# A change to a kernel

A Trainium2 kernel in raw Bass. Each change is traced through the code before it is run; then its result is given, and at the end why.

## The inputs

From the reference program:

~~~python
D_MODEL = 1024
BATCH = 1
SEQ = 1024
DEPTH = 1
DEC_BATCH = 8
DEC_SEQ = 1
PAST_LEN = 4096
PAGE_SIZE = 128
R_HEADS = 8
R_HEAD = 64
D_R = R_HEADS * R_HEAD
W_LORA = 64
A_LORA = 64
D_SHIFT = 3 * D_R + W_LORA + A_LORA
RWKV_SPLITS = (D_R, 2 * D_R, 3 * D_R, 3 * D_R + W_LORA)
RWKV_GN_EPS = 64e-5
N_HEADS = 8
N_KV = 2
HEAD_DIM = 64
D_N = N_HEADS * HEAD_DIM
D_KV = N_KV * HEAD_DIM
CMP_LEN = 32
CMP_STRIDE = 16
CMP_RATIO = CMP_LEN // CMP_STRIDE
SEL_BLOCK = 64
SEL_RATIO = SEL_BLOCK // CMP_STRIDE
N_SELECT = 16
WINDOW = 512
Q_BLOCK = 128
N_BRANCH = 3
P_DIM = 256
NORM_EPS = 1e-6
IN_SIZES = (D_SHIFT, D_R, D_N, D_KV, D_KV, D_KV, D_KV, D_KV, D_KV, N_BRANCH * N_HEADS, D_N, 2 * D_MODEL)
IN_SPLITS = tuple(int(c) for c in np.cumsum(IN_SIZES)[:-1])
D_IN = sum(IN_SIZES)
kernel_name = 'hybrid_rwkv7_nsa_decode_step'
~~~

The reference program's inputs, by name, type and shape:

~~~text
x_prompt: float32 [1, 1024, 1024]
x_sample: float32 [8, 1, 1024]
cache_k_cmp: float32 [1, 320, 128, 2, 64]
cache_v_cmp: float32 [1, 320, 128, 2, 64]
cache_k_sel: float32 [1, 320, 128, 2, 64]
cache_v_sel: float32 [1, 320, 128, 2, 64]
cache_k_win: float32 [1, 8, 512, 2, 64]
cache_v_win: float32 [1, 8, 512, 2, 64]
state_wkv: float32 [1, 8, 8, 64, 64]
state_shift: float32 [1, 8, 1664]
page_table: int32 [8, 32]
p_prompt: float32 [1, 1, 1024, 256]
p_sample: float32 [1, 8, 1, 256]
norm_g: float32 [1, 1024]
w_in: float32 [1, 1024, 6040]
rwkv_mu: float32 [1, 1664]
rwkv_w0: float32 [1, 512]
rwkv_wB: float32 [1, 64, 512]
rwkv_a0: float32 [1, 512]
rwkv_aB: float32 [1, 64, 512]
rwkv_k_k: float32 [1, 512]
rwkv_k_a: float32 [1, 512]
rwkv_r_k: float32 [1, 8, 64]
rwkv_ln_w: float32 [1, 512]
rwkv_ln_b: float32 [1, 512]
cmp_w1: float32 [1, 2, 2, 16, 64, 64]
cmp_b1: float32 [1, 2, 64]
cmp_w2: float32 [1, 2, 64, 64]
proj_r: float32 [1, 512, 1024]
proj_n: float32 [1, 512, 1024]
w_out: float32 [1, 1024, 1024]
w_pe: float32 [1, 256, 1024]
pe_norm_g: float32 [1, 1024]
w_pg: float32 [1, 1024, 1024]
final_norm_g: float32 [1024]
~~~

## The kernel

This version passes the check below. Parts that the changes do not touch are left out, as marked.

~~~python
from contextlib import ExitStack
import concourse.bass as bass
from concourse import mybir
F32 = mybir.dt.float32
I32 = mybir.dt.int32
ALU = mybir.AluOpType
ACT = mybir.ActivationFunctionType
AX = mybir.AxisListType
P = 128
D = 1024
KC = D // P
NP = 1024
NB = 8
NT = NP // P
TT = NP + NB
CG = TT // 3
HD = 64
DR = 512
NPAIR = DR // P
ZT = (3 * DR + 128) // P
# ... lines 21 to 25 left out
OFF_MGR = OFF_ZGN + DR
# ... lines 27 to 29 left out
NORM_EPS = 1e-6
GN_EPS = 64e-5
KAPPA = 0.6065306597126334
V_NG, V_MU, V_W0, V_A0, V_KK, V_KA, V_RK, V_LW, V_LB, V_B1 = 0, 8, 21, 25, 29, 33, 37, 41, 45, 49
NV = 51
# ... lines 35 to 38 left out
        self.eng, self.sem, self.n = eng, sem, 0
# ... lines 40 to 44 left out
class Stage(ExitStack):
# ... lines 46 to 48 left out
    def sem(self, name):
        self.sems.append(self.nc.alloc_semaphore(name))
        return self.sems[-1]
# ... lines 52 to 57 left out
class Stores:
    def __init__(self, sem):
        self.sem, self.n = sem, 0
    def __call__(self, dma):
        self.n += 1
        dma.then_inc(self.sem, 16)
    def wait(self, eng):
        eng.wait_ge(self.sem, 16 * self.n)
def bc(ap, axis, n):
    a = ap.unsqueeze(axis)
# ... lines 68 to 208 stand in the diff
        return ctx.enter_context(nc.sbuf_tensor(name, shape, F32))
    S, T = sb("s_state", [NR, HD, HD]), sb("s_term", [NR, HD, HD])
    vt = sb("s_vec_t", [4 * NB, 6, P])
    v = sb("s_vec", [NR, 6, HD])
    lw, lb = sb("s_lw", [NR, HD]), sb("s_lb", [NR, HD])
    sa, out, dup = sb("s_sa", [NR, HD]), sb("s_out", [NR, HD]), sb("s_dup", [NR, 2, HD])
    mean, var, sq = sb("s_mean", [NR, 1]), sb("s_var", [NR, 1]), sb("s_sq", [NR, HD])
    in_s, vt_ps, vt_o, v_out, v_in, od, sqd, root, dps, dupd, dvd = (ctx.sem(n) for n in (
        "in_state", "sv_turned", "sv_copied", "sv_stored", "sv_loaded", "rs_order", "rs_sq", "rs_root", "rs_turned",
        "rs_dup", "rs_dve"))
# ... lines 219 to 221 left out
    def load(sp):
        sp.dma_start(S[:], x.state_wkv[0].rearrange("b h i j -> (b h) i j")).then_inc(in_s, 16)
        for b in range(NB):
            for dst, src in ((lw, x.rwkv_ln_w), (lb, x.rwkv_ln_b)):
                sp.dma_start(dst[b * 8:(b + 1) * 8, :], src[0].rearrange("(h n) -> h n", n=HD)).then_inc(in_s, 16)
    def turn(pe):
        for a in range(6):
            last = nc.tensor.transpose(k.ps[0:4 * NB, 4 + a // 4, (a % 4) * P:(a % 4 + 1) * P],
                                       k.svT[:, a, :, :].rearrange("p b q -> p (b q)"), k.ident[:])
        last.then_inc(vt_ps, 1)
    def copy(act):
        act.wait_ge(vt_ps, 1)
        nc.scalar.activation(vt[:, 0:4, :], k.ps[0:4 * NB, 4, :].rearrange("p (a n) -> p a n", n=P), ACT.Copy).then_inc(vt_o, 1)
        nc.scalar.activation(vt[:, 4:6, :], k.ps[0:4 * NB, 5, 0:256].rearrange("p (a n) -> p a n", n=P), ACT.Copy).then_inc(vt_o, 1)
# ... lines 236 to 240 left out
    def compute(dve):
        order = Order(dve, od)
# ... lines 243 to 266 left out
        order(nc.vector.scalar_tensor_tensor(out=out[:], in0=out[:], scalar=var[:, 0:1], in1=lw[:], op0=ALU.mult,
                                             op1=ALU.mult))
# ... lines 269 to 271 left out
        for q in range(2):
            h = slice(q * HD, (q + 1) * HD)
            src = k.ps[h, 6, 0:NR].rearrange("p (b t q) -> p q t b", b=NB, q=2)
            order(nc.vector.tensor_tensor(k.bon_s[h], src[:, q], k.bon_s[h], ALU.add))
        order(nc.vector.tensor_tensor(k.zgr[:, :, NP:TT], k.bon_s[:], k.zgr[:, :, NP:TT], ALU.mult))
    def root_(act):
        act.wait_ge(sqd, 1)
        nc.scalar.activation(var[:], var[:], ACT.Sqrt).then_inc(root, 1)
    def turn_back(pe):
        pe.wait_ge(dupd, 2)
        nc.tensor.transpose(k.ps[:, 6, 0:NR], dup[:].rearrange("p a n -> p (a n)"), k.ident[0:NR, 0:NR]).then_inc(dps, 1)
# ... lines 283 to 285 left out
    one.load, one.turn, one.copy, one.spread, one.compute = load, turn, copy, spread, compute
    one.root, one.turn_back, one.store = root_, turn_back, store
    return one
def project_tokens(nc, k, x, o):
    half, quarter = KVW // 2, KVW // 4
    with Stage(nc) as ctx:
        w = ctx.enter_context(nc.sbuf_tensor("w_kv", [P, KC, KVW], F32))
        in_w = [ctx.sem(f"in_wkv{c}") for c in range(KC)]
        summed = ctx.sem("kv_summed")
        out_a = ctx.sem("kv_by_act")
        in_cw, in_dist = ctx.sem("in_cmp_w"), ctx.sem("in_dist")
        one = sample_step(nc, k, x, o, ctx)
        block = ctx.enter_context(nc.Block())
        @block.sync
        def _(sp):
            one.load(sp)
            for c in range(KC):
                sp.dma_start(w[:, c, :], x.w_in[0, c * P:(c + 1) * P, OFF_KV:OFF_KV + KVW]).then_inc(in_w[c], 16)
# ... lines 304 to 309 left out
            sp.wait_ge(out_a, 2 * NT + 4)
            flat = "a t g d -> (a t) (g d)"
            for n, dst in enumerate((o.pk_cmp, o.pv_cmp, o.pk_sel, o.pv_sel, o.pk_win, o.pv_win)):
                lo = 0 if n < 4 else NT // 2
# ... lines 314 to 325 left out
        def _(pe):
            one.turn(pe)
            for i in range(NT):
                for h in range(2):
                    u = 2 * i + h
                    if u >= 4:
                        pe.wait_ge(out_a, u - 3)
                    for c in range(KC):
                        if i == 0 and h == 0:
                            pe.wait_ge(in_w[c], 16)
                        last = nc.tensor.matmul(k.ps[:, u % 4, 0:half], k.xnT[:, c, i * P:(i + 1) * P],
                                                w[:, c, h * half:(h + 1) * half], start=(c == 0), stop=(c == KC - 1))
                    last.then_inc(summed, 1)
# ... lines 339 to 342 left out
            last.then_inc(summed, 1)
            one.turn_back(pe)
        @block.scalar
        def _(act):
            one.copy(act)
            for u in range(2 * NT):
                i, h = u // 2, u % 2
                act.wait_ge(summed, u + 1)
                nc.scalar.activation(k.kvtok[:, i, h * half:(h + 1) * half], k.ps[:, u % 4, 0:half], ACT.Copy).then_inc(out_a, 1)
            act.wait_ge(summed, 2 * NT + 1)
            for t in range(4):
                nc.scalar.activation(k.kvtok[0:NB, NT, t * quarter:(t + 1) * quarter], k.ps[32 * t:32 * t + NB, 7, 0:quarter],
                                     ACT.Copy).then_inc(out_a, 1)
            one.root(act)
        @block.vector
        def _(dve):
            one.compute(dve)
# ... lines 360 to 394 left out
    return {n: np.ascontiguousarray(a, dtype=np.float32) for n, a in t.items()}
def load_tables(nc, k, x, names):
    with Stage(nc) as ctx:
        in_tab = ctx.sem(f"in_tables_{names[0]}")
        block = ctx.enter_context(nc.Block())
        @block.sync
        def _(sp):
            for n in names:
                sp.dma_start(k.tab[n][:], x.tab[n]).then_inc(in_tab, 16)
# ... lines 404 to 420 stand in the diff
        saved, last_t, last_o = ctx.sem("z_saved"), ctx.sem("z_last_turned"), ctx.sem("z_last_copied")
# ... lines 422 to 456 stand in the diff
                    last.then_inc(st_t, 1)
            pe.wait_ge(saved, ZT)
            for t in range(ZT):
                last = nc.tensor.transpose(k.ps[0:NB + 1, t // 4, (t % 4) * P:(t % 4 + 1) * P], zlast[:, t, :],
                                           k.ident[:])
# ... lines 462 to 474 stand in the diff
                nc.scalar.activation(last_rows[:, b * 512:b * 512 + n], k.ps[0:NB + 1, b, 0:n],
                                     ACT.Copy).then_inc(last_o, 1)
# ... lines 477 to 495 stand in the diff
                dve.wait_ge(saved, t + 1)
                dve.wait_ge(diffed, 3 * t + 3)
                nc.vector.scalar_tensor_tensor(out=k.zT[:, t, :], in0=d[:, t % ring, :],
                                               scalar=k.vec[:, V_MU + t:V_MU + t + 1], in1=k.zT[:, t, :],
                                               op0=ALU.mult, op1=ALU.add).then_inc(mixed, 1)
LEVELS = (2, 4, 8, 16, 32)
NU = 2 * NPAIR
HT = NP // 2
SIDE_TILES = 3 * NPAIR
# ... lines 505 to 519 left out
def rwkv_prompt(nc, k, x, o):
    with Stage(nc) as ctx:
        w, s = Named(), Named()
        def sb(name, shape):
            return ctx.enter_context(nc.sbuf_tensor(name, shape, F32))
# ... lines 525 to 532 left out
        w.xc, w.sq = sb("rw_xc", [P, HT]), sb("rw_sq", [P, HT])
# ... lines 534 to 546 left out
        (s.l, s.u, s.gk, s.ta, s.tv, s.tb, s.tk, s.y, s.t, s.x, s.wq, s.mn, s.mnr, s.step, s.o, s.st, s.side) = (
            ctx.sem(f"rw_{n}_ps") for n in ("l", "u", "gk", "ta", "tv", "tb", "tk", "y", "t", "x", "wq", "mn", "mnr", "step", "o",
                                            "state", "side"))
        (s.sgw, s.sga, s.ksqd, s.eid, s.end, s.endsd, s.exd, s.sqd, s.rnroot, s.rsroot) = (ctx.sem(f"rw_{n}_done") for n in (
            "sig_w", "sig_a", "k_squared", "ei", "en", "ends", "ex", "o_squared", "k_root", "o_root"))
        (s.a_out, s.v_out, s.b_out, s.k_out, s.y_out, s.xt_out, s.wq_out, s.o_out, s.side_out) = (
            ctx.sem(f"rw_{n}_out") for n in ("a", "v", "b", "k", "y", "xt", "wq", "o", "side"))
# ... lines 554 to 556 left out
        (s.lm, s.xu, s.gbr, s.x0, s.gka, s.t_out, s.x_out, s.mnr_out, s.s_out, s.st_out) = (
            ctx.sem(f"rw_{n}_out") for n in ("lm", "xu", "gbr", "x0", "gk", "t1", "x", "mnr", "s", "st"))
# ... lines 559 to 561 left out
        block = ctx.enter_context(nc.Block())
# ... lines 563 to 572 left out
        def col(n, m):
# ... lines 574 to 860 left out
        def _(act):
            copied = [0]
            def side_copies(m, slot):
                for g in range(copied[0], side_at(m, slot + 1) // KC):
# ... lines 865 to 872 left out
                    nc.scalar.activation(k.zT[:, 4 * t + p, c * CG:(c + 1) * CG], k.ps[:, SIDE_BANKS[g % 2], 0:CG],
                                         ACT.Identity if t == 2 else ACT.Silu,
                                         scale=k.tab["q_scale"][:, p:p + 1] if t == 2 else 1.0).then_inc(s.side_out, 1)
# ... lines 876 to 916 left out
            def turned(dst, bank):
# ... lines 918 to 1250 left out
def turn_rows(nc, k):
    slots = (0, 1, 2, 4)
    with Stage(nc) as ctx:
        turned, out_a, out_v, gated = ctx.sem("rows_turned"), ctx.sem("rows_by_act"), ctx.sem("rows_by_dve"), ctx.sem("gates")
        block = ctx.enter_context(nc.Block())
# ... lines 1256 to 1270 left out
        def _(act):
            for u in range(0, 8, 2):
                act.wait_ge(turned, u + 1)
                nc.scalar.activation(k.kT[:, u // 2, 0:512], k.ps[:, u % 4, :], ACT.Copy).then_inc(out_a, 1)
            nc.scalar.activation(k.gates[:], k.kvtok[:, 0:NT, 6 * P:KVW], ACT.Sigmoid).then_inc(gated, 1)
            nc.scalar.activation(k.gate_s[:], k.kvtok[0:NB, NT, 6 * P:KVW], ACT.Sigmoid).then_inc(gated, 1)
            nc.scalar.activation(k.row_s[:], k.kvtok[0:NB, NT, 0:6 * P], ACT.Copy).then_inc(gated, 1)
        @block.vector
        def _(dve):
            for u in range(1, 8, 2):
                dve.wait_ge(turned, u + 1)
                nc.vector.tensor_copy(k.kT[:, u // 2, 512:1024], k.ps[:, u % 4, :]).then_inc(out_v, 1)
            dve.wait_ge(turned, 9)
            nc.vector.tensor_copy(k.rowT_s[:], k.ps[:, 4, 0:4 * NB].rearrange("p (a b) -> p a b", b=NB)).then_inc(out_v, 1)
            nc.vector.tensor_tensor(k.q_s[:], k.qT[:, :, NP:TT], bc(k.tab["q_unscale"][:], 2, NB), ALU.mult).then_inc(out_v, 1)
            dve.wait_ge(gated, 1)
            nc.vector.tensor_scalar(k.gates[:, 0, 0:8], k.gates[:, 0, 0:8], k.tab["seen"][:, 0:1], None, ALU.mult).then_inc(out_v, 1)
# ... lines 1288 to 1299 left out
def compress_prompt(nc, k, x):
    nch = NP // 16
    with Stage(nc) as ctx:
        w1, w2 = k.cw1, k.cw2
        first = ctx.enter_context(nc.sbuf_tensor("p_first", [HD, 2, 2, NCMP], F32))
        hid = ctx.enter_context(nc.sbuf_tensor("p_hid", [HD, 2, 2, NCMP], F32))
        conv, fd, hd_, sd, outp, od = (ctx.sem(n) for n in (
            "cmp_conv", "cmp_first", "cmp_hidden", "cmp_silu", "cmp_out_ps", "cmp_out"))
        block = ctx.enter_context(nc.Block())
# ... lines 1309 to 1326 left out
        def _(act):
            act.wait_ge(conv, 1)
            for kv in range(2):
                nc.scalar.activation(first[:, kv, :, :], k.ps[0:HD, 0:2, kv * nch:kv * nch + NCMP], ACT.Identity,
                                     bias=k.vec[0:HD, V_B1 + kv:V_B1 + kv + 1]).then_inc(fd, 1)
            act.wait_ge(hd_, 2)
            nc.scalar.activation(hid[:], hid[:], ACT.Silu).then_inc(sd, 1)
            act.wait_ge(outp, 1)
            nc.scalar.activation(k.kcT[:], k.ps[:, 2, 0:NCMP], ACT.Copy).then_inc(od, 1)
            nc.scalar.activation(k.vc[:], k.ps[0:NCMP, 3, 0:P], ACT.Copy).then_inc(od, 1)
        @block.vector
        def _(dve):
            dve.wait_ge(fd, 2)
            for kv in range(2):
                nc.vector.tensor_tensor(hid[:, kv, :, :], k.ps[HD:P, 0:2, kv * nch + 1:(kv + 1) * nch],
                                        first[:, kv, :, :], ALU.add).then_inc(hd_, 1)
W_SEL, W_WIN, W_CMP = NP, 640, 120
# ... lines 1344 to 1381 left out
        self.place, self.freed, live, at = {}, {}, [], 0
# ... lines 1383 to 1416 left out
def attend_prompt(nc, k, x):
    plan = PromptPlan()
    NPT = AT_SLOTS
    with Stage(nc) as ctx:
        def sb(name, shape):
            return ctx.enter_context(nc.sbuf_tensor(name, shape, F32))
# ... lines 1423 to 1429 left out
        block = ctx.enter_context(nc.Block())
# ... lines 1431 to 1446 left out
        def _(sp):
            k.stores.wait(sp)
# ... lines 1449 to 1528 left out
        def _(dve):
# ... lines 1530 to 1561 left out
            for kind, u in plan.events:
# ... lines 1563 to 1567 left out
                elif kind == "T" and u % 2 == 1:
                    to, src = copied(u)
# ... lines 1570 to 1582 left out
        def _(pool):
            for n in range(plan.N):
                j, i = n // NT, AT_ORDER[n % NT]
                pool.wait_ge(coef, n + 1)
                for br in (1, 2, 0):
                    for g in range(2):
                        at, gate = column(n, br, g), 8 * br + 4 * g + j
                        every = region(n, br, g, 0, plan.width(n, br))
                        nc.gpsimd.tensor_scalar(every, every, ls[:, at:at + 1], k.gates[:, i, gate:gate + 1], ALU.mult,
                                                ALU.mult).then_inc(scaled, 1)
# ... lines 1593 to 1598 left out
def compress_sample(nc, k, x):
    ring, units = 4, [(b, kv) for b in range(NB) for kv in range(2)]
    with Stage(nc) as ctx:
        def sb(name, shape, dt=F32):
            return ctx.enter_context(nc.sbuf_tensor(name, shape, dt))
# ... lines 1604 to 1612 left out
        prep, pt_ps, ix_ps, idx_ok, qz, tr, ta, tv, conv, fd, hd, sd, w2p, w2o, scd, sco = (ctx.sem(n) for n in (
            "sc_prep", "pages_turned", "pages_spread", "idx_ready", "q_spread", "c_turned", "c_by_act", "c_by_dve",
            "c_conv", "c_first", "c_hidden", "c_silu", "c_w2", "c_w2_out", "c_scored", "c_scores_out"))
        block = ctx.enter_context(nc.Block())
        rows = [c[0].rearrange("n (q j) g d -> (n q) (j g d)", j=16) for c in (x.cache_k_cmp, x.cache_v_cmp)]
        @block.sync
        def _(sp):
            sp.dma_start(pt_i[:], x.page_table).then_inc(in_pt, 16)
# ... lines 1621 to 1635 left out
        def _(pe):
# ... lines 1637 to 1644 left out
            def turn(v):
# ... lines 1646 to 1701 left out
        def _(act):
            for v in range(-1, len(units) + 1):
# ... lines 1704 to 1712 left out
                if 0 <= v < len(units):
# ... lines 1714 to 1717 left out
                    nc.scalar.activation(first[:, v % 2], k.ps[0:HD, 4:6, 0:255], ACT.Identity,
                                         bias=k.vec[0:HD, V_B1 + kv:V_B1 + kv + 1]).then_inc(fd, 1)
# ... lines 1720 to 1766 left out
def column_softmax(nc, k, name, s, extra=None):
    m, C = s.shape[0], s.shape[1]
    e = NB if extra is not None else 0
    with Stage(nc) as ctx:
# ... lines 1771 to 1774 left out
        lowd, turned, spread, dgd, shifted, expd, sums, od = (ctx.sem(f"{name}_{n}") for n in (
            "low_done", "low_turned", "low_spread", "diag_done", "shifted", "exped", "sums_ps", "order"))
        block = ctx.enter_context(nc.Block())
# ... lines 1778 to 1794 left out
        def _(act):
            act.wait_ge(shifted, 1)
            nc.scalar.activation(s, s, ACT.Exp, scale=-1.0).then_inc(expd, 1)
            if e:
                act.wait_ge(shifted, 2)
                nc.scalar.activation(extra, extra, ACT.Exp, scale=-1.0).then_inc(expd, 1)
# ... lines 1801 to 1817 left out
class MergeGates:
    def __init__(self, nc, k, x, ctx, name, first, last, banks, place=None):
        self.nc, self.k, self.first, self.banks, self.total = nc, k, first, banks, 3 * (last - first)
        self.w = place if place is not None else ctx.enter_context(nc.sbuf_tensor(f"w_{name}", [P, 2, KC, P], F32))
        self.in_w = [ctx.sem(f"in_w_{name}{n}") for n in range(2)]
        self.summed, self.copied = ctx.sem(f"{name}_summed"), ctx.sem(f"{name}_sigmoid")
        self.rows = x.w_in[0].rearrange("(c p) n -> p c n", p=P)
    def load(self, sp):
        for n in range(self.total // 3):
            if n >= 2:
                sp.wait_ge(self.summed, 3 * (n - 1))
            lo = OFF_MGR + (self.first + n) * P
# ... lines 1830 to 1849 left out
MG_SELECT, MG_SCORE = 2, 6
def select_blocks(nc, k, x):
    NBG, NBLK = 2 * NB, 64
    with Stage(nc) as ctx:
        def sb(name, shape):
            return ctx.enter_context(nc.sbuf_tensor(name, shape, F32))
# ... lines 1856 to 1863 left out
        block = ctx.enter_context(nc.Block())
        mg = MergeGates(nc, k, x, ctx, "mg_select", 0, MG_SELECT, (0, 1, 2, 7))
        @block.sync
        def _(sp):
            sp.dma_start(tie[:], x.tab["tie_mask"]).then_inc(in_t, 16)
            mg.load(sp)
        @block.scalar
        def _(act):
            mg.copies(act, 0, mg.total)
# ... lines 1873 to 1921 left out
def score_sample(nc, k, x):
    ring, NBG = 4, 2 * NB
    with Stage(nc) as ctx:
# ... lines 1925 to 1931 left out
        block = ctx.enter_context(nc.Block())
        k_rows, v_rows = (c[0].rearrange("n (q r) g d -> (n q) (r g d)", r=8) for c in (x.cache_k_sel, x.cache_v_sel))
        steps = [("win", b) for b in range(NB)] + [("sel", n) for n in range(NBG)]
        place = k.mT[:, MG_SCORE:KC, :].rearrange("p a t -> p (a t)")[:, 0:2 * D].rearrange("p (r c n) -> p r c n", r=2, n=P)
# ... lines 1936 to 1939 left out
        def _(sp):
            sp.dma_start(kw[:], x.cache_k_win[0].rearrange("b (p r) g d -> p b (r g d)", r=4)).then_inc(in_kw, 16)
            sp.dma_start(k.vw[:], x.cache_v_win[0].rearrange("b (p r) g d -> p b (r g d)", r=4)).then_inc(in_vw, 16)
            mg.load(sp)
            sp.wait_ge(in_vw, 16)
        @block.gpsimd
        def _(pool):
            def gather(dst, src, n, sem):
                pool.indirect_dma_start(out=dst, out_offset=None, in_=src,
                                        in_offset=bass.IndirectOffsetOnAxis(ap=k.sel_idx[:, n:n + 1], axis=0)).then_inc(sem, 16)
            for n in range(NBG):
                if n >= ring:
                    pool.wait_ge(tr, NB + 2 * (n - ring + 1))
                gather(kt[:, n % ring, :], k_rows, n, in_k[n % ring])
            for n in range(VRING):
                gather(k.vs[:, n, :], v_rows, n, in_v)
            pool.wait_ge(in_v, 16 * VRING)
# ... lines 1957 to 2059 left out
        block = ctx.enter_context(nc.Block())
# ... lines 2061 to 2063 left out
        def _(sp):
            mg.load(sp)
        @block.scalar
        def _(act):
            mg.copies(act, 0, mg.total)
        @block.gpsimd
        def _(pool):
            for n in range(VRING, 2 * NB):
                pool.wait_ge(used, n - VRING + 1)
                pool.indirect_dma_start(out=k.vs[:, n % VRING, :], out_offset=None, in_=v_rows,
                                        in_offset=bass.IndirectOffsetOnAxis(ap=k.sel_idx[:, n:n + 1], axis=0)
                                        ).then_inc(in_v[n % VRING], 16)
# ... lines 2076 to 2117 left out
def merge_branches(nc, k, x):
    ring = 2
    with Stage(nc) as ctx:
# ... lines 2121 to 2124 left out
        in_w = [ctx.sem(f"in_wm{n}") for n in range(ring)]
        in_wo = ctx.sem("in_w_out")
        summed, sigd, termed, added = (ctx.sem(n) for n in ("m_summed", "m_sig", "m_terms", "m_added"))
        block = ctx.enter_context(nc.Block())
# ... lines 2129 to 2163 left out
        def _(act):
            for u in range(3 * KC):
                act.wait_ge(summed, u + 1)
                if u >= 2:
                    act.wait_ge(termed, 2 * (u - 1))
                nc.scalar.activation(sg[:, u % 2], k.ps[:, 4 * (u % 2) + 1, 0:CG], ACT.Sigmoid).then_inc(sigd, 1)
        @block.vector
        def _(dve):
            for u in range(3 * KC):
                dve.wait_ge(sigd, u + 1)
                if u >= 2:
                    dve.wait_ge(added, u - 1)
                gates = (k.mT[:, u // 3, u % 3 * CG:(u % 3 + 1) * CG], sg[:, u % 2, :])
                for n in range(2):
                    nc.vector.tensor_tensor(tt[:, u % 2, n, :], k.ps[:, 4 * (u % 2) + 2 + n, 0:CG], gates[n],
                                            ALU.mult).then_inc(termed, 1)
        @block.gpsimd
        def _(pool):
            for u in range(3 * KC):
                f, g = u // 3, u % 3
                pool.wait_ge(termed, 2 * (u + 1))
                nc.gpsimd.tensor_tensor(k.mT[:, f, g * CG:(g + 1) * CG], tt[:, u % 2, 0, :], tt[:, u % 2, 1, :],
                                        ALU.add).then_inc(added, 1)
def finish_tokens(nc, k, x, o):
    T = NT + 1
    with Stage(nc) as ctx:
        def sb(name, shape):
            return ctx.enter_context(nc.sbuf_tensor(name, shape, F32))
# ... lines 2192 to 2198 left out
        in_x = [ctx.sem(f"in_xr{n}") for n in range(2)]
# ... lines 2200 to 2204 left out
        block = ctx.enter_context(nc.Block())
        def rows(i):
# ... lines 2207 to 2212 left out
        def _(sp):
# ... lines 2214 to 2221 left out
            for i in range(T):
                if i >= 2:
                    sp.wait_ge(y0, i - 1)
                src = x.x_sample[:, 0, :] if i == NT else x.x_prompt[0, i * P:(i + 1) * P, :]
# ... lines 2226 to 2288 left out
        def _(act):
            for v in range(T):
# ... lines 2291 to 2294 left out
                nc.scalar.activation(hT[:, :, 0:m], k.ps[:, 2:4, :].rearrange("p b (c n) -> p (b c) n", n=P)[:, :, 0:m],
                                     ACT.Copy).then_inc(ht_out, 1)
# ... lines 2297 to 2299 left out
                nc.scalar.activation(junk[0:m], k.ps[0:m, 6:8, :].rearrange("p b n -> p (b n)"), ACT.Square,
                                     accum_out=ms[0:m, 0, v:v + 1]).then_inc(e_sq, 1)
                act.wait_ge(var, 2 * v + 1)
                nc.scalar.activation(ms[0:m, 0, v:v + 1], ms[0:m, 0, v:v + 1], ACT.Sqrt).then_inc(root, 1)
# ... lines 2304 to 2309 left out
                nc.scalar.activation(junk[0:m], y[0:m, v % 2, :], ACT.Square, accum_out=ms[0:m, 1, v:v + 1]).then_inc(y_sq, 1)
                act.wait_ge(var, 2 * v + 2)
                nc.scalar.activation(ms[0:m, 1, v:v + 1], ms[0:m, 1, v:v + 1], ACT.Sqrt).then_inc(root, 1)
        @block.gpsimd
        def _(pool):
            pool.wait_ge(in_g, 48)
            for v in range(T):
                m = rows(v)
                pool.wait_ge(gat, v + 1)
                nc.gpsimd.tensor_tensor(y[0:m, v % 2, :], y[0:m, v % 2, :], gpe[0:m], ALU.mult).then_inc(ge, 1)
                pool.wait_ge(ge, v + 1)
                nc.gpsimd.tensor_tensor(y[0:m, v % 2, :], y[0:m, v % 2, :], h[0:m, v % 2, :], ALU.add).then_inc(y0, 1)
        @block.vector
        def _(dve):
            def rstd(n, v):
                m = rows(v)
                a = ms[0:m, n, v:v + 1]
                nc.vector.tensor_scalar(a, a, 1.0 / D, NORM_EPS, ALU.mult, ALU.add).then_inc(var, 1)
                dve.wait_ge(root, 2 * v + n + 1)
                nc.vector.reciprocal(a, a).then_inc(rs, 1)
                dve.wait_ge(rs, 2 * v + n + 1)
                return a
            def summed(i):
                m = rows(i)
                dve.wait_ge(h_ps, i + 1)
                dve.wait_ge(in_x[i % 2], 16 * (i // 2 + 1))
# ... lines 2336 to 2343 left out
            nc.vector.tensor_copy(pT[:, :, NP:TT], k.ps[:, 4, 0:2 * NB].rearrange("p (a b) -> p a b", b=NB)).then_inc(p_o, 1)
# ... lines 2345 to 2360 left out
def hybrid_trunk(nc, tables, ins, outs):
    x, o = Named(), Named()
    x.tab = tables
    (x.x_prompt, x.x_sample, x.cache_k_cmp, x.cache_v_cmp, x.cache_k_sel, x.cache_v_sel, x.cache_k_win,
     x.cache_v_win, x.state_wkv, x.state_shift, x.page_table, x.p_prompt, x.p_sample, x.norm_g, x.w_in,
     x.rwkv_mu, x.rwkv_w0, x.rwkv_wB, x.rwkv_a0, x.rwkv_aB, x.rwkv_k_k, x.rwkv_k_a, x.rwkv_r_k,
     x.rwkv_ln_w, x.rwkv_ln_b, x.cmp_w1, x.cmp_b1, x.cmp_w2, x.proj_r, x.proj_n, x.w_out, x.w_pe,
# ... lines 2368 to 2370 left out
    with ExitStack() as ctx:
        k = Named()
        k.tab = {}
        def sb(name, shape, dt=F32):
            return ctx.enter_context(nc.sbuf_tensor(name, shape, dt))
        k.stores = Stores(ctx.enter_context(nc.semaphore("stored")))
        k.y_stored = [ctx.enter_context(nc.semaphore(f"y_stored{n}")) for n in range(2)]
        k.ps = ctx.enter_context(nc.psum_tensor("ps", [P, 8, 512], F32))
        k.ident = sb("ident", [P, P])
        k.ones = sb("ones", [P, P])
        k.bdones = sb("bdones", [P, P])
        k.bd64 = sb("bd64", [P, P])
        k.bdrk = sb("bdrk", [P, NPAIR, P])
        k.vec = sb("vec", [P, NV])
        k.omka = sb("omka", [P, NPAIR])
        early = ctx.enter_context(ExitStack())
        def sb(name, shape):
# ... lines 2388 to 2395 stand in the diff
        zT = k.zT = sb("zT", [P, ZT, TT])
        k.tab["seen"], k.tab["q_unscale"] = sb("seen", [P, 1]), sb("q_unscale", [P, NPAIR])
        k.zgr, k.zgn, k.qT = zT[:, 0:4, :], zT[:, 4:8, :], zT[:, 8:12, :]
# ... lines 2399 to 2405 stand in the diff
        k.rowT_s = sb("rowT_s", [P, 4, NB])
        k.q_s = sb("q_s", [P, NPAIR, NB])
        cmp_w = ExitStack()
        k.cw1 = cmp_w.enter_context(nc.sbuf_tensor("cmp_w1", [P, 2, 16, 2, HD], F32, side="right"))
        k.cw2 = cmp_w.enter_context(nc.sbuf_tensor("cmp_w2", [HD, 2, HD], F32, side="right"))
        with ExitStack() as pr:
            def psb(name, shape):
                return pr.enter_context(nc.sbuf_tensor(name, shape, F32))
            k.kvtok = psb("kvtok", [P, NT + 1, KVW])
            k.dist_sel, k.dist_near = zT[:, 12, 0:W_SEL], psb("dist_near", [P, W_WIN + W_CMP])
            project_tokens(nc, k, x, o)
            k.kT = psb("kT", [P, 4, NP])
# ... lines 2418 to 2423 left out
        with ExitStack() as sa:
            def ssb(name, shape, dt=F32):
                return sa.enter_context(nc.sbuf_tensor(name, shape, dt))
            tables = ("page_of", "mod8", "cmp_bias", "dup8", "slot_no", "block_pos", "slot_of", "own_row", "win_bias",
                      "sel_bias")
            for n in tables:
                k.tab[n] = ssb(n, list(x.tab[n].shape))
# ... lines 2431 to 2440 left out
            k.mT = ctx.enter_context(nc.sbuf_tensor("mT", [P, KC, TT], F32, side="right"))
# ... lines 2442 to 2476 left out
    for name, shape in _OUTS:
# ... lines 2478 to 2484 left out
~~~

## The check

Each version is built for the chip and then run in the instruction-level simulator with its race detector on. The run must end, and the outputs must be finite and agree with the reference within bounds. A version can fail by a data race, a semaphore race, a deadlock, NaN or inf, wrong values, a read of memory that it has not written, or a refusal by the build. The simulator fills memory that was never written with NaN and refuses most reads of bytes that still belong to an earlier tile.

## Change 1, to the kernel above

~~~diff
--- before.py
+++ after.py
@@ -68,141 +68,6 @@
     shape = list(a.shape)
     shape[axis] = n
     return a.broadcast_to(shape)
-def make_constants(nc, k, x):
-    with Stage(nc) as ctx:
-        rows = ctx.enter_context(nc.sbuf_tensor("vec_rows", [NV, P], F32))
-        in_vec = ctx.sem("in_vec")
-        zeroed = ctx.sem("const_zeroed")
-        made = ctx.sem("const_made")
-        vec_t = ctx.sem("vec_transposed")
-        vec_o = ctx.sem("vec_copied")
-        block = ctx.enter_context(nc.Block())
-        @block.gpsimd
-        def _(pool):
-            nc.gpsimd.memset(k.ident[:], 0.0).then_inc(zeroed, 1)
-            nc.gpsimd.memset(rows[:], 0.0).then_inc(zeroed, 1)
-            nc.gpsimd.memset(k.ones[:], 1.0).then_inc(zeroed, 1)
-            nc.gpsimd.memset(k.bdones[:], 0.0).then_inc(zeroed, 1)
-            pool.wait_ge(zeroed, 4)
-            nc.gpsimd.affine_select(out=k.ident[:], in_=k.ident[:], compare_op=ALU.not_equal, fill=1.0, base=0,
-                                    pattern=[[-1, P]], channel_multiplier=1).then_inc(made, 1)
-        @block.sync
-        def _(sp):
-            sp.wait_ge(zeroed, 4)
-            for col, src in ((V_NG, x.norm_g[0].rearrange("(a p) -> a p", p=P)),
-                             (V_MU, x.rwkv_mu[0].rearrange("(a p) -> a p", p=P)),
-                             (V_W0, x.rwkv_w0[0].rearrange("(a p) -> a p", p=P)),
-                             (V_A0, x.rwkv_a0[0].rearrange("(a p) -> a p", p=P)),
-                             (V_KK, x.rwkv_k_k[0].rearrange("(a p) -> a p", p=P)),
-                             (V_KA, x.rwkv_k_a[0].rearrange("(a p) -> a p", p=P)),
-                             (V_RK, x.rwkv_r_k[0].rearrange("(a b) p -> a (b p)", b=2)),
-                             (V_LW, x.rwkv_ln_w[0].rearrange("(a p) -> a p", p=P)),
-                             (V_LB, x.rwkv_ln_b[0].rearrange("(a p) -> a p", p=P)),
-                             (V_B1, x.cmp_b1[0])):
-                n, w = src.shape
-                sp.dma_start(rows[col:col + n, 0:w], src).then_inc(in_vec, 16)
-        @block.tensor
-        def _(pe):
-            pe.wait_ge(in_vec, 160)
-            pe.wait_ge(made, 3)
-            nc.tensor.transpose(k.ps[:, 0, 0:NV], rows[:], k.ident[0:NV, 0:NV]).then_inc(vec_t, 1)
-        @block.vector
-        def _(dve):
-            dve.wait_ge(zeroed, 4)
-            nc.vector.memset(k.bdones[0:HD, 0:HD], 1.0).then_inc(made, 1)
-            nc.vector.memset(k.bdones[HD:P, HD:P], 1.0).then_inc(made, 1)
-            dve.wait_ge(vec_t, 1)
-            nc.vector.tensor_copy(k.vec[:], k.ps[:, 0, 0:NV]).then_inc(vec_o, 1)
-            dve.wait_ge(vec_o, 1)
-            dve.wait_ge(made, 3)
-            nc.vector.tensor_scalar(k.bd64[:], k.bdones[:], 1.0 / HD, None, ALU.mult)
-            nc.vector.tensor_scalar(k.omka[:], k.vec[:, V_KA:V_KA + NPAIR], -1.0, 1.0, ALU.mult, ALU.add).then_inc(vec_o, 1)
-            dve.wait_ge(vec_o, 2)
-            for p in range(NPAIR):
-                nc.vector.tensor_scalar(k.bdrk[:, p, :], k.bdones[:], k.vec[:, V_RK + p:V_RK + p + 1], None,
-                                        ALU.mult).then_inc(vec_o, 1)
-            dve.wait_ge(vec_o, 2 + NPAIR)
-def norm_and_transpose(nc, k, x):
-    with Stage(nc) as ctx:
-        xt = ctx.enter_context(nc.sbuf_tensor("x_tok", [P, NT + 1, D], F32))
-        sq = ctx.enter_context(nc.sbuf_tensor("x_sq", [P, D], F32))
-        ss = ctx.enter_context(nc.sbuf_tensor("x_ss", [P, NT + 1], F32))
-        sd = ctx.enter_context(nc.sbuf_tensor("x_sd", [P, NT + 1], F32))
-        in_x = [ctx.sem(f"in_x{i}") for i in range(NT + 1)]
-        squared = ctx.sem("x_squared")
-        ms_done = ctx.sem("x_meansq")
-        rooted = ctx.sem("x_rooted")
-        rs_done = ctx.sem("x_rstd")
-        normed = ctx.sem("x_normed")
-        turned = ctx.sem("x_turned")
-        out_a = ctx.sem("xt_by_act")
-        out_v = ctx.sem("xt_by_dve")
-        block = ctx.enter_context(nc.Block())
-        groups = [(0, 4), (4, NT + 1)]
-        @block.sync
-        def _(sp):
-            for i in range(NT):
-                sp.dma_start(xt[:, i, :], x.x_prompt[0, i * P:(i + 1) * P, :]).then_inc(in_x[i], 16)
-            sp.dma_start(xt[0:NB, NT, :], x.x_sample[:, 0, :]).then_inc(in_x[NT], 16)
-        @block.gpsimd
-        def _(pool):
-            nc.gpsimd.memset(ss[:], 0.0).then_inc(ms_done, 1)
-        @block.scalar
-        def _(act):
-            act.wait_ge(ms_done, 1)
-            for n, (lo, hi) in enumerate(groups):
-                for i in range(lo, hi):
-                    m = NB if i == NT else P
-                    act.wait_ge(in_x[i], 16)
-                    if i:
-                        act.wait_ge(squared, i)
-                    nc.scalar.activation(sq[0:m, :], xt[0:m, i, :], ACT.Square,
-                                         accum_out=ss[0:m, i:i + 1]).then_inc(squared, 1)
-                act.wait_ge(ms_done, n + 2)
-                nc.scalar.activation(sd[:, lo:hi], sd[:, lo:hi], ACT.Sqrt).then_inc(rooted, 1)
-            for u in range(0, 17, 2):
-                act.wait_ge(turned, u + 1)
-                if u < 16:
-                    tg, kc = u // KC, u % KC
-                    nc.scalar.activation(k.xnT[:, kc, tg * 512:(tg + 1) * 512], k.ps[:, u % 4, :], ACT.Identity,
-                                         scale=k.vec[:, V_NG + kc:V_NG + kc + 1]).then_inc(out_a, 1)
-        @block.vector
-        def _(dve):
-            for n, (lo, hi) in enumerate(groups):
-                dve.wait_ge(squared, hi)
-                nc.vector.tensor_scalar(sd[:, lo:hi], ss[:, lo:hi], 1.0 / D, NORM_EPS, ALU.mult,
-                                        ALU.add).then_inc(ms_done, 1)
-                dve.wait_ge(rooted, n + 1)
-                nc.vector.reciprocal(sd[:, lo:hi], sd[:, lo:hi]).then_inc(rs_done, 1)
-                dve.wait_ge(rs_done, n + 1)
-                for i in range(lo, hi):
-                    m = NB if i == NT else P
-                    nc.vector.tensor_scalar(xt[0:m, i, :], xt[0:m, i, :], sd[0:m, i:i + 1], None,
-                                            ALU.mult).then_inc(normed, 1)
-            for u in range(1, 16, 2):
-                dve.wait_ge(turned, u + 1)
-                tg, kc = u // KC, u % KC
-                nc.vector.tensor_scalar(k.xnT[:, kc, tg * 512:(tg + 1) * 512], k.ps[:, u % 4, :],
-                                        k.vec[:, V_NG + kc:V_NG + kc + 1], None, ALU.mult).then_inc(out_v, 1)
-            dve.wait_ge(turned, 17)
-            nc.vector.tensor_tensor(k.xnT[:, :, NP:TT], k.ps[:, 0, 0:KC * NB].rearrange("p (a b) -> p a b", b=NB),
-                                    bc(k.vec[:, V_NG:V_NG + KC], 2, NB), ALU.mult).then_inc(out_v, 1)
-        @block.tensor
-        def _(pe):
-            for u in range(16):
-                tg, kc = u // KC, u % KC
-                pe.wait_ge(normed, groups[tg][1])
-                if u >= 4:
-                    pe.wait_ge(out_v if u % 2 else out_a, (u - 4) // 2 + 1)
-                for t in range(4):
-                    last = nc.tensor.transpose(k.ps[:, u % 4, t * P:(t + 1) * P],
-                                               xt[:, tg * 4 + t, kc * P:(kc + 1) * P], k.ident[:])
-                last.then_inc(turned, 1)
-            pe.wait_ge(out_a, 7)
-            for kc in range(KC):
-                last = nc.tensor.transpose(k.ps[:, 0, kc * NB:(kc + 1) * NB], xt[0:NB, NT, kc * P:(kc + 1) * P],
-                                           k.ident[0:NB, 0:NB])
-            last.then_inc(turned, 1)
 def sample_step(nc, k, x, o, ctx):
     NR = NB * 8
     def sb(name, shape):
@@ -404,17 +269,29 @@
             sp.wait_ge(in_tab, 16 * len(names))
 RW_TABLES = ("ident2", "upper1", "lower", "level_mask", "gmask", "chunk_mask", "q_scale")
 EARLY_TABLES = RW_TABLES + ("seen", "q_unscale")
-def project_shifted(nc, k, x, o):
+Z_FIRST = 4
+def project_input(nc, k, x, o):
     ring, w_ring = 4, 4
+    order = ([(n, g) for g in range(3) for n in range(Z_FIRST)] + [(n, g) for n in range(Z_FIRST, ZT) for g in range(3)])
+    place = {ng: u for u, ng in enumerate(order)}
+    done_at = [1 + max(place[n, g] for g in range(3)) for n in range(ZT)]
     with Stage(nc) as ctx:
         def sb(name, shape):
             return ctx.enter_context(nc.sbuf_tensor(name, shape, F32))
+        rows = sb("vec_rows", [NV, P])
+        xt, sq = sb("x_tok", [P, NT + 1, D]), sb("x_sq", [P, D])
+        ss, sd, eps = sb("x_ss", [P, NT + 1]), sb("x_sd", [P, NT + 1]), sb("x_eps", [P, 1])
         w = sb("w_z", [P, w_ring, KC, P])
         st_rows = sb("shift_rows", [NB, ZT * P])
         st = sb("shift_T", [P, ZT, NB])
         zlast = sb("z_last", [P, ZT, NB + 1])
         last_rows = sb("last_rows", [NB + 1, ZT * P])
         d = sb("z_diff", [P, ring, TT])
+        in_vec, zeroed, made, eye_made, vec_t, vec_o = (ctx.sem(n) for n in (
+            "in_vec", "const_zeroed", "const_made", "ident_made", "vec_transposed", "vec_copied"))
+        in_x = [ctx.sem(f"in_x{i}") for i in range(NT + 1)]
+        squared, rooted, rs_done, normed, turned, out_a, out_v = (ctx.sem(n) for n in (
+            "x_squared", "x_rooted", "x_rstd", "x_normed", "x_turned", "xt_by_act", "xt_by_dve"))
         in_w = [ctx.sem(f"in_w_z{n}") for n in range(w_ring)]
         in_st, st_t, st_o, in_tabs = ctx.sem("in_shift"), ctx.sem("shift_turned"), ctx.sem("shift_copied"), ctx.sem("in_rw_tabs")
         summed, copied = ctx.sem("z_summed"), ctx.sem("z_copied")
@@ -422,35 +299,91 @@
         diffed, mixed, lora_in = ctx.sem("z_diffed"), ctx.sem("z_mixed"), ctx.sem("tanh_done")
         block = ctx.enter_context(nc.Block())
         w_rows = x.w_in[0].rearrange("(c p) n -> p c n", p=P)
+        def tokens(i):
+            return NB if i == NT else P
         @block.sync
         def _(sp):
-            for n in range(ZT):
+            def weights(n):
                 if n >= w_ring:
-                    sp.wait_ge(summed, 3 * (n - w_ring + 1))
+                    sp.wait_ge(summed, done_at[n - w_ring])
                 sp.dma_start(w[:, n % w_ring], w_rows[:, :, n * P:(n + 1) * P]).then_inc(in_w[n % w_ring], 16)
-                if n == w_ring - 1:
-                    sp.dma_start(st_rows[:], x.state_shift[0]).then_inc(in_st, 16)
-                    for name in EARLY_TABLES:
-                        sp.dma_start(k.tab[name][:], x.tab[name]).then_inc(in_tabs, 16)
+            for i in range(3):
+                sp.dma_start(xt[:, i, :], x.x_prompt[0, i * P:(i + 1) * P, :]).then_inc(in_x[i], 16)
+            weights(0)
+            for i in range(3, NT):
+                sp.dma_start(xt[:, i, :], x.x_prompt[0, i * P:(i + 1) * P, :]).then_inc(in_x[i], 16)
+                if i in (4, 6):
+                    weights(i // 2 - 1)
+            sp.dma_start(xt[0:NB, NT, :], x.x_sample[:, 0, :]).then_inc(in_x[NT], 16)
+            weights(3)
+            sp.dma_start(st_rows[:], x.state_shift[0]).then_inc(in_st, 16)
+            for name in EARLY_TABLES:
+                sp.dma_start(k.tab[name][:], x.tab[name]).then_inc(in_tabs, 16)
+            for n in range(w_ring, ZT):
+                weights(n)
             sp.wait_ge(in_tabs, 16 * len(EARLY_TABLES))
             sp.wait_ge(last_o, 4)
             k.stores(sp.dma_start(o.p_shift[0], last_rows[0:1, :]))
             k.stores(sp.dma_start(o.s_shift[0], last_rows[1:NB + 1, :]))
             k.stores.wait(sp)
+        @block.gpsimd
+        def _(pool):
+            nc.gpsimd.memset(rows[:], 0.0).then_inc(zeroed, 1)
+            nc.gpsimd.memset(k.ident[:], 0.0).then_inc(zeroed, 1)
+            nc.gpsimd.memset(k.bdones[:], 0.0).then_inc(zeroed, 1)
+            nc.gpsimd.memset(eps[:], NORM_EPS).then_inc(zeroed, 1)
+            nc.gpsimd.memset(k.ones[:], 1.0).then_inc(zeroed, 1)
+            pool.wait_ge(zeroed, 5)
+            nc.gpsimd.affine_select(out=k.ident[:], in_=k.ident[:], compare_op=ALU.not_equal, fill=1.0, base=0,
+                                    pattern=[[-1, P]], channel_multiplier=1).then_inc(eye_made, 1)
+            pool.wait_ge(st_o, 1)
+            for t in range(ZT):
+                if t >= ring:
+                    pool.wait_ge(mixed, t - ring + 1)
+                pool.wait_ge(copied, done_at[t])
+                s = d[:, t % ring, :]
+                nc.gpsimd.tensor_scalar(s[:, 0:1], k.zT[:, t, 0:1], -1.0, None, ALU.mult).then_inc(diffed, 1)
+                nc.gpsimd.tensor_tensor(s[:, 1:NP], k.zT[:, t, 0:NP - 1], k.zT[:, t, 1:NP], ALU.subtract).then_inc(diffed, 1)
+                nc.gpsimd.tensor_tensor(s[:, NP:TT], st[:, t, :], k.zT[:, t, NP:TT], ALU.subtract).then_inc(diffed, 1)
         @block.tensor
         def _(pe):
-            for n in range(ZT):
-                pe.wait_ge(in_w[n % w_ring], 16 * (n // w_ring + 1))
-                for g in range(3):
-                    u = 3 * n + g
-                    if u >= 6:
-                        pe.wait_ge(copied, u - 5)
-                    for c in range(KC):
-                        last = nc.tensor.matmul(k.ps[:, u % 6, 0:CG], w[:, n % w_ring, c, :],
-                                                k.xnT[:, c, g * CG:(g + 1) * CG], start=(c == 0), stop=(c == KC - 1))
-                    last.then_inc(summed, 1)
-                if n == 0:
+            def turn(i):
+                pe.wait_ge(normed, i + 1)
+                m = tokens(i)
+                for b in range(2):
+                    if i:
+                        pe.wait_ge(out_v if b else out_a, i)
+                    for c in range(4):
+                        kc = 4 * b + c
+                        last = nc.tensor.transpose(k.ps[:, 6 + b, c * P:c * P + m], xt[0:m, i, kc * P:(kc + 1) * P],
+                                                   k.ident[0:m, 0:m])
+                    last.then_inc(turned, 1)
+            def product(u):
+                n, g = order[u]
+                if g == 0 or u >= 3 * Z_FIRST:
+                    pe.wait_ge(in_w[n % w_ring], 16 * (n // w_ring + 1))
+                last_tile = min(NT, ((g + 1) * CG - 1) // P)
+                pe.wait_ge(out_a, last_tile + 1)
+                pe.wait_ge(out_v, last_tile + 1)
+                if u >= 6:
+                    pe.wait_ge(copied, u - 5)
+                for c in range(KC):
+                    last = nc.tensor.matmul(k.ps[:, u % 6, 0:CG], w[:, n % w_ring, c, :], k.xnT[:, c, g * CG:(g + 1) * CG],
+                                            start=(c == 0), stop=(c == KC - 1))
+                last.then_inc(summed, 1)
+            pe.wait_ge(in_vec, 160)
+            pe.wait_ge(eye_made, 1)
+            nc.tensor.transpose(k.ps[:, 0, 0:NV], rows[:], k.ident[0:NV, 0:NV]).then_inc(vec_t, 1)
+            for i in range(3):
+                turn(i)
+            pe.wait_ge(vec_o, 1)
+            for u in range(len(order)):
+                product(u)
+                if u + 3 <= NT:
+                    turn(u + 3)
+                if u == NT:
                     pe.wait_ge(in_st, 16)
+                    pe.wait_ge(out_v, NT + 1)
                     for t in range(ZT):
                         last = nc.tensor.transpose(k.ps[:, 7, t * NB:(t + 1) * NB], st_rows[:, t * P:(t + 1) * P],
                                                    k.ident[0:NB, 0:NB])
@@ -462,13 +395,47 @@
             last.then_inc(last_t, 1)
         @block.scalar
         def _(act):
-            for n in range(ZT):
-                for g in range(3):
-                    u = 3 * n + g
-                    act.wait_ge(summed, u + 1)
-                    nc.scalar.activation(k.zT[:, n, g * CG:(g + 1) * CG], k.ps[:, u % 6, 0:CG], ACT.Copy).then_inc(copied, 1)
-                act.wait_ge(copied, 3 * (n + 1))
-                nc.scalar.activation(zlast[:, n, :], k.zT[:, n, NP - 1:TT], ACT.Copy).then_inc(saved, 1)
+            act.wait_ge(zeroed, 1)
+            for col, src in ((V_NG, x.norm_g[0].rearrange("(a p) -> a p", p=P)),
+                             (V_MU, x.rwkv_mu[0].rearrange("(a p) -> a p", p=P)),
+                             (V_W0, x.rwkv_w0[0].rearrange("(a p) -> a p", p=P)),
+                             (V_A0, x.rwkv_a0[0].rearrange("(a p) -> a p", p=P)),
+                             (V_KK, x.rwkv_k_k[0].rearrange("(a p) -> a p", p=P)),
+                             (V_KA, x.rwkv_k_a[0].rearrange("(a p) -> a p", p=P)),
+                             (V_RK, x.rwkv_r_k[0].rearrange("(a b) p -> a (b p)", b=2)),
+                             (V_LW, x.rwkv_ln_w[0].rearrange("(a p) -> a p", p=P)),
+                             (V_LB, x.rwkv_ln_b[0].rearrange("(a p) -> a p", p=P)),
+                             (V_B1, x.cmp_b1[0])):
+                n, width = src.shape
+                act.dma_start(rows[col:col + n, 0:width], src).then_inc(in_vec, 16)
+            def turned_out(i):
+                m = tokens(i)
+                if i == 0:
+                    act.wait_ge(vec_o, 1)
+                act.wait_ge(turned, 2 * i + 1)
+                for c in range(4):
+                    last = nc.scalar.activation(k.xnT[:, c, i * P:i * P + m], k.ps[:, 6, c * P:c * P + m], ACT.Identity,
+                                                scale=k.vec[:, V_NG + c:V_NG + c + 1])
+                last.then_inc(out_a, 1)
+            act.wait_ge(zeroed, 5)
+            for i in range(NT + 1):
+                m = tokens(i)
+                act.wait_ge(in_x[i], 16)
+                if i:
+                    act.wait_ge(squared, i)
+                nc.scalar.activation(sq[0:m, :], xt[0:m, i, :], ACT.Square, accum_out=ss[0:m, i:i + 1]).then_inc(squared, 1)
+                act.wait_ge(squared, i + 1)
+                nc.scalar.activation(sd[0:m, i:i + 1], ss[0:m, i:i + 1], ACT.Sqrt, bias=eps[0:m], scale=1.0 / D).then_inc(rooted, 1)
+                if i >= 2:
+                    turned_out(i - 2)
+            for i in (NT - 1, NT):
+                turned_out(i)
+            for u, (n, g) in enumerate(order):
+                act.wait_ge(summed, u + 1)
+                nc.scalar.activation(k.zT[:, n, g * CG:(g + 1) * CG], k.ps[:, u % 6, 0:CG], ACT.Copy).then_inc(copied, 1)
+                if g == 2:
+                    act.wait_ge(copied, u + 1)
+                    nc.scalar.activation(zlast[:, n, :], k.zT[:, n, NP - 1:TT], ACT.Copy).then_inc(saved, 1)
             act.wait_ge(last_t, 1)
             for b in range(4):
                 n = min(4, ZT - 4 * b) * P
@@ -477,19 +444,36 @@
             act.wait_ge(mixed, ZT)
             nc.scalar.activation(k.zT[0:HD, ZT - 1, :], k.zT[0:HD, ZT - 1, :], ACT.Tanh).then_inc(lora_in, 1)
             act.wait_ge(lora_in, 1)
-        @block.gpsimd
-        def _(pool):
-            pool.wait_ge(st_o, 1)
-            for t in range(ZT):
-                if t >= ring:
-                    pool.wait_ge(mixed, t - ring + 1)
-                pool.wait_ge(copied, 3 * (t + 1))
-                s = d[:, t % ring, :]
-                nc.gpsimd.tensor_scalar(s[:, 0:1], k.zT[:, t, 0:1], -1.0, None, ALU.mult).then_inc(diffed, 1)
-                nc.gpsimd.tensor_tensor(s[:, 1:NP], k.zT[:, t, 0:NP - 1], k.zT[:, t, 1:NP], ALU.subtract).then_inc(diffed, 1)
-                nc.gpsimd.tensor_tensor(s[:, NP:TT], st[:, t, :], k.zT[:, t, NP:TT], ALU.subtract).then_inc(diffed, 1)
         @block.vector
         def _(dve):
+            dve.wait_ge(zeroed, 5)
+            nc.vector.memset(k.bdones[0:HD, 0:HD], 1.0).then_inc(made, 1)
+            nc.vector.memset(k.bdones[HD:P, HD:P], 1.0).then_inc(made, 1)
+            dve.wait_ge(vec_t, 1)
+            nc.vector.tensor_copy(k.vec[:], k.ps[:, 0, 0:NV]).then_inc(vec_o, 1)
+            def turned_out(i):
+                m = tokens(i)
+                dve.wait_ge(turned, 2 * i + 2)
+                for c in range(4):
+                    last = nc.vector.tensor_scalar(k.xnT[:, 4 + c, i * P:i * P + m], k.ps[:, 7, c * P:c * P + m],
+                                                   k.vec[:, V_NG + 4 + c:V_NG + 5 + c], None, ALU.mult)
+                last.then_inc(out_v, 1)
+            dve.wait_ge(vec_o, 1)
+            for i in range(NT + 1):
+                m = tokens(i)
+                dve.wait_ge(rooted, i + 1)
+                nc.vector.reciprocal(sd[0:m, i:i + 1], sd[0:m, i:i + 1]).then_inc(rs_done, 1)
+                dve.wait_ge(rs_done, i + 1)
+                nc.vector.tensor_scalar(xt[0:m, i, :], xt[0:m, i, :], sd[0:m, i:i + 1], None, ALU.mult).then_inc(normed, 1)
+                if i:
+                    turned_out(i - 1)
+            turned_out(NT)
+            nc.vector.tensor_scalar(k.omka[:], k.vec[:, V_KA:V_KA + NPAIR], -1.0, 1.0, ALU.mult, ALU.add).then_inc(vec_o, 1)
+            dve.wait_ge(made, 2)
+            nc.vector.tensor_scalar(k.bd64[:], k.bdones[:], 1.0 / HD, None, ALU.mult).then_inc(vec_o, 1)
+            for p in range(NPAIR):
+                nc.vector.tensor_scalar(k.bdrk[:, p, :], k.bdones[:], k.vec[:, V_RK + p:V_RK + p + 1], None,
+                                        ALU.mult).then_inc(vec_o, 1)
             dve.wait_ge(st_t, 1)
             nc.vector.tensor_copy(st[:], k.ps[:, 7, 0:ZT * NB].rearrange("p (a b) -> p a b", b=NB)).then_inc(st_o, 1)
             for t in range(ZT):
@@ -2388,8 +2372,6 @@
             return early.enter_context(nc.sbuf_tensor(name, shape, F32))
         k.mT = None
         k.xnT = sb("xnT", [P, KC, TT])
-        make_constants(nc, k, x)
-        norm_and_transpose(nc, k, x)
         k.svT = sb("svec", [P, 6, NB, NPAIR])
         k.bon_s = sb("bon_s", [P, NPAIR, NB])
         k.wkv = sb("wkv", [HD, 8, HD])
@@ -2399,7 +2381,7 @@
         with ExitStack() as rw:
             for n in RW_TABLES:
                 k.tab[n] = rw.enter_context(nc.sbuf_tensor(n, list(x.tab[n].shape), F32))
-            project_shifted(nc, k, x, o)
+            project_input(nc, k, x, o)
             rwkv_prompt(nc, k, x, o)
         k.gate_s = sb("gate_s", [NB, 24])
         k.row_s = sb("row_s", [NB, 6 * P])
~~~

### Trace

1. Hunks in diff order.
 - Lines 68-208: `make_constants` and `norm_and_transpose` are removed, with their stages, semaphores and end-of-block waits.
 - Header of `project_input`: adds `order`, `place`, `done_at`, the tiles `vec_rows`, `x_tok`, `x_sq`, `x_ss`, `x_sd`, `x_eps` and about 22 semaphores.
 - SP: token loads interleave with `weights(n)`, whose wait becomes `done_at[n - w_ring]`.
 - Pool: five memsets, `affine_select`, then the old difference loop with `copied >= done_at[t]`.
 - PE: vec transpose in bank 0, `turn(i)` in banks 6 and 7, `product(u)` in banks 0-5, shift transposes in bank 7.
 - ACT: ten DMAs into `rows`, square/sqrt per tile, `turned_out` from bank 6, copies in `order`.
 - DVE: constants, normalisation, `turned_out` from bank 7, then the old mix.
 - Call sites: two calls go, one is renamed.

2. The order tables. ZT = 13, so `order` has 12 + 27 = 39 entries. Entries 0-3 are (0..3, g=0), 4-7 are g=1, 8-11 are g=2, and 12 onward is (4,0),(4,1),(4,2). `done_at[0..3]` = 9, 10, 11, 12. `done_at[4]` = 1+14 = 15, and `done_at[12]` = 39.

3. Can a weight slot be overwritten while in use? `weights(4)` waits `summed >= 9`, and product 8 is (0,2), the last reader of slot 0. `weights(7)` waits 12, product 11 being (3,2). `weights(12)` waits `done_at[8]` = 27, which is product 26 = (8,2). On the reader side, u=0..3 wait `in_w[n] >= 16`; u=12 waits `in_w[0] >= 32`; n=12 waits 64 after four loads. Products 4-11 skip the wait, but PE already observed it at g=0. A second DMA on a slot is issued only after the first is consumed, so no two loads in flight share a semaphore.

4. The constants. Is `rows` safe for the ACT DMAs? The first Pool instruction is `memset(rows[:], 0.0).then_inc(zeroed, 1)` and ACT waits `zeroed >= 1`. All increments come from Pool; each Q7 core takes instructions in order and completion needs all eight, so 1 means the rows memset. Ten DMAs give 160, the PE wait. ACT is an HWDGE issuer and nothing is cast or transposed. `affine_select` follows `zeroed >= 5`, and PE waits `eye_made >= 1`. Row coverage ends at V_B1+2 = 51 = NV, with the half rows filled by the memset.

5. `bdones`: Pool's memset precedes the DVE quadrant memsets through `zeroed >= 5`. `bd64` and `bdrk` read after `made >= 2`. `omka` reads `vec` after `vec_o >= 1`. The removed wait `vec_o >= 2 + NPAIR` was the DVE's own. Here the DVE runs on through 13 mixes, ACT waits `mixed >= ZT`, and VectorE's queue is strict FIFO, so these results precede that.

6. Statistics. The old code zeroed `ss` and took the root over all 128 partitions. Is column 8 now read past partition 7? The root is `sd[0:m, i:i + 1]` from `ss[0:m, i:i + 1]`, and the reciprocal and multiply also use 0:m, so m=8 throughout. Does `accum_out` need a zero seed? The Trainium skill page "ScalarE activation tables: per-element evaluation and per-set limits" describes adding the results along the free dimension in the engine's accumulator, not onto the destination; whether that accumulator starts fresh is not spelled out. The old zeroing also served the full-partition root, so its absence is no clear fault. The formula is sqrt(ss/1024 + eps), equal to the old one. `eps` is ready through `zeroed >= 5`. Same-engine hazards have waits: `squared >= i` before rewriting `sq`, `squared >= i + 1` before reading `ss`, `rs_done >= i + 1` before using `sd`. DVE overwrites `xt` only after `rooted >= i+1`, which lies behind the square's read.

7. Transposes. Turn 0 fills bank 6, turned=1, then bank 7, turned=2. ACT waits 2i+1 and DVE 2i+2, matching. Turn 1 waits `out_a >= 1` and `out_v >= 1`, so tile 0 was evacuated. Only the fourth evacuation increments. Is that enough for the first three? The skill's page "PSUM — Partial Sum Buffer" calls ScalarE and VectorE queues strict FIFO with updates on completion, so the fourth finishing implies the others. For i=8, input [8,128] and `ident[0:8,0:8]` give [128,8], landing at xnT 1024:1032. Scale columns are 0-3 on ACT and 4-7 on DVE. ACT waits `vec_o >= 1` at i=0.

8. Progress of the first trips. PE does turns 0-2; ACT reaches `turned_out(0)` at i=2, `turned_out(1)` at i=3, `turned_out(2)` at i=4. DVE does `turned_out(2)` after normalising tile 3. Product 0 has last_tile = 343//128 = 2 and waits 3 on both. ACT's work at i=3 and i=4 needs only loads, which SP issues unwaited. Turn 3 needs normed 4 and `out_a >= 3`: both available. Turn 4, after product 1, needs `out_a >= 4`, made by ACT at i=5 from turn 3.

9. Middle trips. Product 4 is (0,1), last_tile = 687//128 = 5, waiting 6. Turn 5 came after product 2, ACT serves it at i=7 and DVE at i=6. Turn 7 follows product 4; turn 8 follows product 5 and needs `out_a >= 8`, which ACT gives after its loop. Product 6 waits `copied >= 1`; could ACT be stuck before its copies? ACT needs turned 17, from turn 8, which PE issued before product 6. No cycle appears. Product 8 has last_tile 8 and waits 9 on both, supplied by turn 8.

10. PSUM banks. Product 0 writes bank 0 after `vec_o >= 1`, behind DVE's read of it. Products reuse u%6 with `copied >= u - 5`: u=6 needs 1, u=38 needs 33, which is copy 32 in bank 2, and 38%6 = 2. Bank 7's shift transposes follow `out_v >= NT + 1` = 9, the last DVE read there. They use 104 columns. The final transposes in banks 0-3 wait `saved >= 13`, behind all 39 copies.

11. Difference loop. Pool at t=0 waits copied 9, covering (0,2); t=3 waits 12; t=4 waits 15; t=12 waits 39. `saved` fires when g==2, at u = 8,9,10,11,14..., in n order, so `saved >= t + 1` still names tile t. `st` is written before `st_o`; DVE reaches that copy after PE's u==8 block, which needs nothing from Pool. Ring reuse keeps `mixed >= t - ring + 1`.

12. Space. The stage holds 512+36864+4096+76+16384+6656+416+468+6656+16512 = 88640 bytes. Outside it are constants 4316, xnT 33024, svec/bon/wkv 2944 and zT plus two small tables 53684, or 93968. That is 182608, leaving about 30,200 of the about 212,800 usable for the seven RW tables. Their shapes are left out; mostly mask-sized names make an overflow unlikely, yet the total is not closed. Semaphores stay below the 256 on the core, of which some are reserved.

13. Weighing. No failing access or circular wait was found. The riskiest new access is PE's read of `xnT` while later tiles are still being normalised; it is closed by `pe.wait_ge(out_a, last_tile + 1)` and its `out_v` twin. Residual risks are table space and ordering through only the fourth evacuation's increment. The forecast is that this version passes.

Verdict before the run: it passes the check (chance of passing: 86 in 100).

### Result

The version passed the check. It also gave the right result on a Trainium2 chip.

## Why change 1 passed

A near version failed with a semaphore race:

~~~text
SemaphoreRace: PE (I-175) waits for semaphore $105 const_made >= 1, which can be met by DVE (I-976) (incremented it to 1) and also by Pool (I-106) (incremented it to 3): on hardware the wait may pass after either.
~~~

From that version to this one:

~~~diff
--- before.py
+++ after.py
@@ -288,6 +288,6 @@
         last_rows = sb("last_rows", [NB + 1, ZT * P])
         d = sb("z_diff", [P, ring, TT])
-        in_vec, zeroed, made, vec_t, vec_o = (ctx.sem(n) for n in (
-            "in_vec", "const_zeroed", "const_made", "vec_transposed", "vec_copied"))
+        in_vec, zeroed, made, eye_made, vec_t, vec_o = (ctx.sem(n) for n in (
+            "in_vec", "const_zeroed", "const_made", "ident_made", "vec_transposed", "vec_copied"))
         in_x = [ctx.sem(f"in_x{i}") for i in range(NT + 1)]
         squared, rooted, rs_done, normed, turned, out_a, out_v = (ctx.sem(n) for n in (
@@ -336,5 +336,5 @@
             pool.wait_ge(zeroed, 5)
             nc.gpsimd.affine_select(out=k.ident[:], in_=k.ident[:], compare_op=ALU.not_equal, fill=1.0, base=0,
-                                    pattern=[[-1, P]], channel_multiplier=1).then_inc(made, 1)
+                                    pattern=[[-1, P]], channel_multiplier=1).then_inc(eye_made, 1)
             pool.wait_ge(st_o, 1)
             for t in range(ZT):
@@ -373,5 +373,5 @@
                 last.then_inc(summed, 1)
             pe.wait_ge(in_vec, 160)
-            pe.wait_ge(made, 1)
+            pe.wait_ge(eye_made, 1)
             nc.tensor.transpose(k.ps[:, 0, 0:NV], rows[:], k.ident[0:NV, 0:NV]).then_inc(vec_t, 1)
             for i in range(3):
@@ -470,5 +470,5 @@
             turned_out(NT)
             nc.vector.tensor_scalar(k.omka[:], k.vec[:, V_KA:V_KA + NPAIR], -1.0, 1.0, ALU.mult, ALU.add).then_inc(vec_o, 1)
-            dve.wait_ge(made, 3)
+            dve.wait_ge(made, 2)
             nc.vector.tensor_scalar(k.bd64[:], k.bdones[:], 1.0 / HD, None, ALU.mult).then_inc(vec_o, 1)
             for p in range(NPAIR):
~~~

The easiest place to break is PE's first read of `k.ident`. In the removed `make_constants`, `made` had three increments, Pool's `affine_select` and two DVE memsets of `k.bdones`. Both readers waited for the full 3, so it did not matter who came first.

The new code lets PE start before the `bdones` work is done, so it waits for only part of the setup. In the near version that was `pe.wait_ge(made, 1)` on the shared semaphore. The message shows the flaw: `const_made >= 1` can be met by DVE (I-976), or by Pool (I-106), which raised it to 3 in that run. DVE and Pool both start after `zeroed >= 5` and nothing orders them. If a `bdones` memset came first, PE could transpose with `ident` still zero or half built, giving a wrong `k.vec` (likely; not run).

This version gives the identity its own `eye_made`, with one increment by `affine_select`, and PE waits `eye_made >= 1`. `made` keeps only DVE's two memsets and the wait becomes `made >= 2`, its full count.

The deciding rule comes from the message: a wait for part of a semaphore's count must not be satisfiable by the increment of either of two unordered engines. The counts come from the code. The tile and product handshakes also hold: `pe.wait_ge(out_a, last_tile + 1)` with its `out_v` twin guards `xnT`.

The trace in hindsight. The forecast was right. Steps 7 to 10 closed the new pipeline. Steps 4 and 5 named `eye_made >= 1` and `made >= 2` but never asked who increments each, so the risk that the near version met was closed only in passing.

Step 8 is false: "ACT's work at i=3 and i=4 needs only loads". It also calls `turned_out(1)` and `turned_out(2)`, waiting `turned >= 3` and `turned >= 5`; turns 1 and 2 come before product 0, so progress holds.

Step 12 rested on left-out RW table shapes and step 6 on a guess about the accumulator's start. The build settles the space doubt; the simulator and chip results show that the missing zeroing of `ss` does no harm here.

To carry over. When a change lets a consumer wait for part of a setup count, list every engine that increments that semaphore; if unordered increments from two engines can meet the threshold, the wait proves nothing about the one needed.
